# A change to a kernel

A Trainium2 kernel in raw Bass. Each change is traced through the code before it is run; then its result is given, and at the end why.

## The inputs

From the reference program:

~~~python
D_MODEL = 1024
BATCH = 1
SEQ = 1024
DEPTH = 1
D_MIX = D_MODEL
LRU_WIDTH = D_MIX // 2
LRU_BLOCKS = 8
LRU_BLOCK = LRU_WIDTH // LRU_BLOCKS
CONV_WIDTH = 4
LRU_C = 8.0
ATT_HEAD_DIM = 64
ATT_WIDTH = D_MIX - LRU_WIDTH
ATT_HEADS = ATT_WIDTH // (2 * ATT_HEAD_DIM)
ATT_V_DIM = 2 * ATT_HEAD_DIM
Q_BLOCK = 128
ROPE_THETA = 10000.0
D_FF = 4 * D_MODEL
NORM_EPS = 1e-6
IN_COLS = 2 * LRU_WIDTH + 3 * ATT_WIDTH
kernel_name = "hymba_style_rglru_diffattn_layer"
_drawn_inputs = setup_inputs
def setup_inputs(seed: int = 0) -> dict:
    key = jax.random.key(seed)
    ks = jax.random.split(key, 24)
    f32 = jnp.float32
    L = DEPTH
    def nrm(k, shape, scale):
        return jax.random.normal(k, shape, f32) * scale
    def gain(k, n):
        return 1.0 + 0.02 * jax.random.normal(k, (L, n), f32)
    u = jax.random.uniform(ks[10], (L, LRU_WIDTH), f32, 0.9, 0.999)
    a0 = u ** (1.0 / LRU_C)
    lru_lambda = jnp.log(a0) - jnp.log1p(-a0)
    return {
        "x": jax.random.normal(ks[0], (BATCH, SEQ, D_MODEL), f32),
        "norm_mix_pre": gain(ks[1], D_MODEL),
        "w_in": nrm(ks[2], (L, D_MODEL, IN_COLS), D_MODEL ** -0.5),
        "conv_w": nrm(ks[3], (L, CONV_WIDTH, LRU_WIDTH), CONV_WIDTH ** -0.5),
        "conv_b": nrm(ks[4], (L, LRU_WIDTH), 0.01),
        "w_gate_a": nrm(ks[5], (L, LRU_BLOCKS, LRU_BLOCK, LRU_BLOCK), LRU_BLOCK ** -0.5),
        "b_gate_a": nrm(ks[6], (L, LRU_WIDTH), 0.01),
        "w_gate_x": nrm(ks[7], (L, LRU_BLOCKS, LRU_BLOCK, LRU_BLOCK), LRU_BLOCK ** -0.5),
        "b_gate_x": nrm(ks[8], (L, LRU_WIDTH), 0.01),
        "lru_lambda": lru_lambda,
        "lambda_q1": nrm(ks[11], (L, ATT_HEAD_DIM), 0.1),
        "lambda_k1": nrm(ks[12], (L, ATT_HEAD_DIM), 0.1),
        "lambda_q2": nrm(ks[13], (L, ATT_HEAD_DIM), 0.1),
        "lambda_k2": nrm(ks[14], (L, ATT_HEAD_DIM), 0.1),
        "att_head_norm": gain(ks[15], ATT_V_DIM),
        "w_out": nrm(ks[16], (L, D_MIX, D_MODEL), D_MIX ** -0.5),
        "norm_mix_post": gain(ks[17], D_MODEL),
        "norm_mlp_pre": gain(ks[18], D_MODEL),
        "w_up": nrm(ks[19], (L, D_MODEL, D_FF), D_MODEL ** -0.5),
        "w_down": nrm(ks[20], (L, D_FF, D_MODEL), D_FF ** -0.5),
        "norm_mlp_post": gain(ks[21], D_MODEL),
    }
def setup_inputs(seed=0):
    import zlib
    import numpy as np
    out = dict(_drawn_inputs(seed))
    spreads = {}
    factors = {'b_gate_a': 64.0,
     'b_gate_x': 64.0,
     'att_head_norm': 4.179,
     'norm_mix_post': 10.267,
     'norm_mlp_pre': 40.568,
     'norm_mlp_post': 54.55,
     'conv_b': 5.164}
    for name, (base, spread) in spreads.items():
        noise = np.random.default_rng([zlib.crc32(name.encode()), seed]).standard_normal(out[name].shape)
        drawn = base * np.exp(spread * noise) if base else spread * noise
        out[name] = __import__('jax').numpy.asarray(drawn.astype(out[name].dtype))
    for name, factor in factors.items():
        out[name] = (out[name] * factor).astype(out[name].dtype)
    return out
~~~

## The kernel

This version passes the check below. Parts that the changes do not touch are left out, as marked.

~~~python
import math
from contextlib import ExitStack
import numpy as np
import concourse.bass as bass
from concourse import mybir
F32 = mybir.dt.float32
F32R = mybir.dt.float32r
ACT = mybir.ActivationFunctionType
ALU = mybir.AluOpType
AX = mybir.AxisListType
P = 128
D = 1024
T = 1024
KC = D // P
TT = T // P
HALF = 512
LRU = D // 2
LC = LRU // P
HEADS = 4
FF = 4 * D
TAPS = 4
EPS = 1e-6
LAM_INIT = 0.8 - 0.6 * math.exp(-0.3 * 0)
Q_SCALE = 64 ** -0.5
LRU_C = 8.0
GELU_A = 0.044715
GELU_S = 2.0 * math.sqrt(2.0 / math.pi)
MASKED = -1e30
N_LRU = 2 * LC
N_V = 4
N_QK = 2 * HEADS
N_OUT = 8
P_V = N_LRU
P_QK = P_V + N_V
P_OUT = P_QK + N_QK
P_UP = P_OUT + N_OUT
GROUPS = FF // (2 * P)
PIECES = P_UP + 4 * GROUPS
C_GPRE, C_GMLP = 0, KC
C_CONVW = 2 * KC
C_CONVB = C_CONVW + TAPS * LC
C_BA = C_CONVB + LC
C_BX = C_BA + LC
C_LAM = C_BX + LC
C_HEADG = C_LAM + LC
NCOLS = C_HEADG + 1
def build(nc, x, weights, gate_weights, columns, lam_rows, post_gains, rope, constants, y_spill, out):
    with ExitStack() as ctx:
        ctx.enter_context(nc.allow_non_contiguous_dma(reason="small parameters"))
        base = (nc.sbuf_base + 63) // 64 * 64
        KB = 1024
# ... lines 52 to 57 left out
        def sb(name, shape, dt, offset):
            return nc.alloc_sbuf_tensor_at(name, shape, dt, offset=offset)
# ... lines 60 to 62 left out
        yacc = [sb("yacc0", [P, 4, D], F32, at_x + 16 * KB), sb("yacc1", [P, 4, D], F32, at_x + 48 * KB)]
# ... lines 64 to 66 left out
        u_t = sb("u_t", [P, LC, T], F32, at_y)
# ... lines 68 to 72 left out
        x_sb = sb("x_sb", [P, TT, D], F32, at_v)
        vh = sb("vh", [P, TT, HALF], F32R, at_v)
        vl = sb("vl", [P, TT, HALF], F32R, at_v + 16 * KB)
        h_sb = sb("h_sb", [P, TT, D], F32, at_v)
        raw = [sb(f"raw{s}", [P, D], F32, at_w + 4 * s * KB) for s in range(2)]
        wh = [sb(f"wh{s}", [P, D], F32R, at_w + (8 + 4 * s) * KB) for s in range(2)]
        wl = [sb(f"wl{s}", [P, D], F32R, at_w + (16 + 4 * s) * KB) for s in range(2)]
# ... lines 80 to 100 left out
        g_out = sb("g_out", [P, D], F32, at_w)
        out_junk = sb("out_junk", [P, D], F32, at_w + 4 * KB)
        small_at = [at_c]
        def small(name, shape, dt=F32):
            t = sb(name, shape, dt, small_at[0])
            n = 4
            for s in shape[1:]:
                n *= s
            small_at[0] += (n + 31) // 32 * 32
            assert small_at[0] <= nc.sbuf_usable_end
            return t
        ident = small("ident", [P, P])
        ident_r = small("ident_r", [P, P], F32R)
        mask_r = small("mask_r", [P, P], F32R)
        ones = small("ones", [P, P])
        cols = small("cols", [P, NCOLS])
        spl = small("spl", [P, 2, LC])
        tiny = small("tiny", [P, 6, LC])
        lam_e = small("lam_e", [P, 4])
        mean_sq = small("mean_sq", [P, 4, TT])
        var = small("var", [P, TT])
        root = small("root", [P, TT])
        t1 = small("t1", [P, TT])
        t2 = small("t2", [P, TT])
        rstd = small("rstd", [P, 4, TT])
        head_gain = small("head_gain", [P, 1])
# ... lines 127 to 135 left out
        lam_raw = sb("lam_raw", [P, 4, 64], F32, at_s + 18 * KB)
        mask_raw = sb("mask_raw", [P, P], F32, at_s + 19 * KB)
        pair = [ctx.enter_context(nc.psum_tensor(f"pair{j}", [P, 2 * HALF], F32)) for j in range(4)]
        def bank(b):
            return pair[b // 2][:, HALF * (b % 2):HALF * (b % 2) + HALF]
        def sem(name):
            return ctx.enter_context(nc.semaphore(name))
        x_loaded = [sem(f"x_loaded{i}") for i in range(4)]
        small_loaded = sem("small_loaded")
        gates_loaded = sem("gates_loaded")
        raw_loaded = [sem(f"raw_loaded{s}") for s in range(2)]
        w_hi = sem("w_hi")
        w_lo = sem("w_lo")
        piece_used = sem("piece_used")
        const_ready = sem("const_ready")
        lam_step = sem("lam_step")
        act_step = sem("act_step")
        dve_step = sem("dve_step")
        dve_chain = sem("dve_chain")
        conv_step = sem("conv_step")
        gelu_step = sem("gelu_step")
        scan_step = sem("scan_step")
        rope_step = sem("rope_step")
        squares = sem("squares")
        var_ready = sem("var_ready")
        root_ready = sem("root_ready")
        scaled = sem("scaled")
        tr_done = sem("tr_done")
        tr_hi = sem("tr_hi")
        tr_lo = sem("tr_lo")
        lru_copied = sem("lru_copied")
# ... lines 167 to 229 left out
        down_done = sem("down_done")
        y_added = sem("y_added")
        fin_sq = sem("fin_sq")
        fin_var = sem("fin_var")
        fin_root = sem("fin_root")
        g_out_loaded = sem("g_out_loaded")
        fin_done = sem("fin_done")
        stored = sem("stored")
        block = ctx.enter_context(nc.Block())
        def mm3(pe, o, a_hi, a_lo, b_hi, b_lo, first, last):
            pe.matmul(o, a_hi, b_hi, start=first, stop=False)
            pe.matmul(o, a_hi, b_lo, start=False, stop=False)
            return pe.matmul(o, a_lo, b_hi, start=False, stop=last)
        def groups_upto(s):
            return sum(n % TT // 4 + 1 for n in range(s + 1))
        def pieces_of(t):
            return t[:, :].rearrange("p (k c) -> p k c", c=P)
        @block.sync
        def _(sp):
            for i in range(4):
                sp.dma_start(x_sb[:, 2 * i:2 * i + 2, :],
                             x[0].rearrange("(t p) d -> p t d", p=P)[:, 2 * i:2 * i + 2, :]).then_inc(x_loaded[i], 16)
            for s in range(2):
                sp.dma_start(raw[s][:, :], weights[s]).then_inc(raw_loaded[s], 16)
            with sp.Fori(0, PIECES // 2 - 1) as i:
                for s in range(2):
                    sp.wait_ge(w_lo, 2 * i + s + 1)
                    sp.dma_start(raw[s][:, :], weights[2 * i + s + 2]).then_inc(raw_loaded[s], 16)
            sp.wait_ge(w_lo, PIECES)
            sp.dma_start(g_out[:, :], post_gains[1].partition_broadcast(P)).then_inc(g_out_loaded, 16)
            for t in range(TT):
                sp.wait_ge(fin_done, t + 1)
                sp.dma_start(out[0, P * t:P * t + P, :], h_sb[:, t, :]).then_inc(stored, 16)
            sp.wait_ge(stored, 16 * TT)
        @block.gpsimd
        def _(pool):
            pool.dma_start(cols[:, :], columns).then_inc(small_loaded, 16)
            pool.dma_start(ident[:, :], constants[0]).then_inc(small_loaded, 16)
            pool.dma_start(mask_raw[:, :], constants[1]).then_inc(small_loaded, 16)
            pool.dma_start(lam_raw[:, :, :], lam_rows.partition_broadcast(P)).then_inc(small_loaded, 16)
            pool.wait_ge(tr_done, 16)
            pool.dma_start(gw_raw[:, :, :, :], gate_weights).then_inc(gates_loaded, 16)
            for c in range(LC):
                pool.wait_ge(lru_done, c + 1)
                pool.dma_start(y_spill[c], lru_y[:, :]).then_inc(lru_spilled, 16)
            pool.wait_ge(lru_spilled, 16 * LC)
            pool.dma_start(cos_t[:, :, :], rope).then_inc(rope_loaded, 16)
            pool.wait_ge(scores, 2 * 8 * HEADS)
            pool.dma_start(lru_raw[:, :, :], y_spill.rearrange("c p t -> p c t")).then_inc(lru_back, 16)
            pool.wait_ge(spread_done, 2 * HEADS)
            pool.dma_start(g_post[:, :], post_gains[0].partition_broadcast(P)).then_inc(g_post_loaded, 16)
            for t in range(TT):
                if t >= 2:
                    pool.wait_ge(h_done, t - 1)
                pool.dma_start(x_re[:, t % 2, :], x[0, P * t:P * t + P, :]).then_inc(x_back[t % 2], 16)
            pool.wait_ge(tr_done, 32)
            nc.gpsimd.memset(yacc[0][:, :, :], 0.0).then_inc(acc_zero, 1)
            nc.gpsimd.memset(yacc[1][:, :, :], 0.0).then_inc(acc_zero, 1)
        @block.tensor
        def _(pe):
            def transposes(src, round_):
                for hf in range(2):
                    pe.wait_ge(scaled if round_ == 0 else hm_scaled, 4 * (hf + 1))
                    for k in range(KC):
                        n = 16 * round_ + 8 * hf + k
                        if n % 16 >= 8:
                            pe.wait_ge(tr_lo, n - 7)
                        for t in range(4):
                            mm = pe.transpose(bank(k)[:, P * t:P * t + P],
                                              src[:, 4 * hf + t, P * k:P * k + P], ident[:, :])
                        mm.then_inc(tr_done, 1)
            def feature_piece(slot, out_pair, rh, rl):
                for hf in range(2):
                    o = out_pair[:, HALF * hf:HALF * hf + HALF]
                    for k in range(KC):
                        cols_ = slice(HALF * hf, HALF * hf + HALF)
                        mm = mm3(pe, o, pieces_of(wh[slot])[:, k, :], pieces_of(wl[slot])[:, k, :],
                                 rh[:, k, cols_], rl[:, k, cols_], k == 0, k == KC - 1)
                    yield mm
# ... lines 309 to 316 left out
                        mm = mm3(pe, bank(t), xh[:, k, tok], xl[:, k, tok], wh[slot][:, w_cols],
                                 wl[slot][:, w_cols], k == 0, k == KC - 1)
                        if k == KC - 1:
                            mm.then_inc(out_bank, 1)
                if j < KC // 2 - 1:
                    mm.then_inc(piece_used, 1)
            pe.wait_ge(small_loaded, 64)
            transposes(x_sb, 0)
            with pe.Fori(0, LC) as c:
                for s in range(2):
                    pe.wait_ge(w_lo, 2 * c + s + 1)
                    if s == 0:
                        pe.wait_ge(tr_lo, 16)
# ... lines 330 to 341 left out
            for j in range(N_V):
                pe.wait_ge(w_lo, P_V + j + 1)
                token_piece(j % 2, j, False)
            with pe.Fori(0, HEADS) as h:
                for s in range(2):
                    pe.wait_ge(w_lo, 2 * h + P_QK + s + 1)
                    if s == 0:
                        pe.wait_ge(v_lo, TT // 2)
# ... lines 350 to 378 left out
            def transpose_step(s):
                i = s % TT
                pe.wait_ge(w_done, s + 1)
                for b in range(i // 4 + 1):
                    g = groups_before[0]
                    if g >= 2:
                        pe.wait_ge(wt_lo, g - 1)
                    for kb in range(4 * b, min(4 * b + 4, i + 1)):
                        mm = pe.transpose(bank(4 + g % 2)[:, P * (kb - 4 * b):P * (kb - 4 * b) + P],
                                          probs[:, s % 2, 0, P * kb:P * kb + P], ident[:, :])
                    mm.then_inc(wt_done, 1)
                    groups_before[0] += 1
# ... lines 391 to 406 left out
            def sumsq_step(j):
                pe.wait_ge(o_squared, j + 1)
                for i in range(2):
                    col = 2 * j + i
                    mm = pe.matmul(bank(7)[:, col:col + 1], o_sq[:, j % 2, P * i:P * i + P], ones[:, 0:1],
                                   start=True, stop=True)
                mm.then_inc(sumsq_done, 1)
# ... lines 414 to 435 left out
            for j in range(N_OUT):
                pe.wait_ge(w_lo, P_OUT + j + 1)
                token_piece(j % 2, j % 4, j >= 4)
            pe.wait_ge(y_copied, 2 * TT)
            transposes(hm_s, 1)
            def up(g2):
                for cc in range(2):
                    f = g2 + cc
                    if isinstance(g2, int) and g2 == 0:
                        pe.wait_ge(w_lo, P_UP + cc + 1)
                    else:
                        pe.wait_ge(w_lo, 2 * g2 + (P_UP - 2) + cc + 1)
                    n = 0
                    for mm in feature_piece(cc, pair[cc], yh, yl):
                        mm.then_inc(up_done, 1)
                        n += 1
            def up_waits(g2):
                pe.wait_ge(relu_done, 2 * g2)
            def down(g, par, wait_piece):
                pe.wait_ge(act_lo, 4 * g + 4)
                pe.wait_ge(w_lo, wait_piece)
                for t in range(TT):
                    if t >= 2:
                        pe.wait_ge(y_added, 8 * g + t - 1)
                    elif not (isinstance(g, int) and g == 0):
                        pe.wait_ge(y_added, 8 * g + t - 1)
                    tok = slice(P * t, P * t + P)
                    for hf in range(2):
                        o = pair[2 + t % 2][:, HALF * hf:HALF * hf + HALF]
                        for cc in range(2):
                            a = 2 * par + cc
                            mm = mm3(pe, o, xh[:, a, tok], xl[:, a, tok],
                                     wdh[:, cc, HALF * hf:HALF * hf + HALF],
                                     wdl[:, cc, HALF * hf:HALF * hf + HALF], cc == 0, cc == 1)
                    mm.then_inc(down_done, 1)
            pe.wait_ge(tr_lo, 32)
            up(0)
# ... lines 473 to 475 left out
            with pe.Fori(0, (GROUPS - 2) // 2) as i:
                for par in range(2):
                    g = 2 * i + par + 1
                    up_waits(2 * g + 2)
                    up(2 * g + 2)
                    down(g, 1 - par, 4 * g + P_UP + 6)
            down(GROUPS - 1, (GROUPS - 1) % 2, PIECES)
        @block.scalar
        def _(act):
            def hi(p, dst, slot_wait=None):
                s = slot_wait[2]
                act.wait_ge(raw_loaded[s], slot_wait[3])
                if slot_wait[0] is not None:
                    act.wait_ge(slot_wait[0], slot_wait[1])
                act.activation(dst, raw[s][:, :], ACT.Copy).then_inc(w_hi, 1)
            def hi_early(p):
                free = None if p < 2 else p - 1
                hi(p, wh[p % 2][:, :], (piece_used if free else None, free, p % 2, 16 * (p // 2 + 1)))
            act.wait_ge(small_loaded, 64)
            act.activation(ident_r[:, :], ident[:, :], ACT.Copy)
            act.activation(mask_r[:, :], mask_raw[:, :], ACT.Copy).then_inc(act_step, 1)
            hi_early(0)
            hi_early(1)
            for t in range(TT):
                if t % 2 == 0:
                    act.wait_ge(x_loaded[t // 2], 16)
                if t >= 2:
                    act.wait_ge(squares, t - 1)
                act.activation(u_t[:, t % 2, :], x_sb[:, t, :], ACT.Square,
                               accum_out=mean_sq[:, 0, t:t + 1]).then_inc(squares, 1)
                if t % 4 == 3:
                    act.wait_ge(var_ready, t // 4 + 1)
                    act.activation(root[:, t - 3:t + 1], var[:, t - 3:t + 1], ACT.Sqrt).then_inc(root_ready, 1)
            def split_hi(n0, dst, gain0):
                for hf in range(2):
                    for k in range(KC):
                        n = n0 + 8 * hf + k
                        act.wait_ge(tr_done, n + 1)
                        act.activation(dst[:, k, HALF * hf:HALF * hf + HALF], bank(k), ACT.Copy,
                                       scale=cols[:, gain0 + k:gain0 + k + 1]).then_inc(tr_hi, 1)
            split_hi(0, xh, C_GPRE)
            act.wait_ge(lam_step, 1)
            act.activation(lam_e[:, 2:4], lam_e[:, 0:2], ACT.Exp)
            act.activation(tiny[:, 1, :], tiny[:, 0, :], ACT.Exp, scale=-1.0).then_inc(act_step, 1)
            act.wait_ge(gates_loaded, 16)
            act.wait_ge(dve_step, 1)
            for c in range(LC):
                act.wait_ge(piece_used, 2 * c + 1)
                act.activation(u_t[:, c, :], pair[0][:, :], ACT.Copy).then_inc(lru_copied, 1)
                hi(None, wh[0][:, :], (piece_used, 2 * c + 1, 0, 16 * c + 32))
                act.wait_ge(conv_done, c + 1)
                act.activation(gwh[:, :, :], gw_raw[:, c, :, :], ACT.Copy)
                act.activation(xch[:, :], xc_t[:, c, :], ACT.Copy).then_inc(xc_hi, 1)
                act.wait_ge(piece_used, 2 * c + 2)
                act.activation(gel[:, c, :], pair[1][:, :], ACT.Copy).then_inc(lru_copied, 1)
                act.wait_ge(lru_copied, 2 * c + 2)
                act.wait_ge(gelu_done, c)
                act.activation(lru_g[:, :], gel[:, c, :], ACT.Square).then_inc(gelu_sq, 1)
                hi(None, wh[1][:, :], (piece_used, 2 * c + 2, 1, 16 * c + 32))
                act.wait_ge(gates_done, 2 * c + 1)
                act.activation(dec[:, c, :], pair[2][:, :], ACT.Sigmoid,
                               bias=cols[:, bass.ds(c + C_BA, 1)]).then_inc(sig_done, 1)
                act.wait_ge(gates_done, 2 * c + 2)
                act.wait_ge(ix_done, c)
                act.activation(lru_a[:, :], pair[3][:, :], ACT.Sigmoid,
                               bias=cols[:, bass.ds(c + C_BX, 1)]).then_inc(sig_done, 1)
                act.wait_ge(gelu_in, c + 1)
                act.activation(lru_g[:, :], lru_g[:, :], ACT.Sigmoid, scale=GELU_S).then_inc(gelu_sig, 1)
                act.wait_ge(sig_done, 2 * c + 2)
                act.activation(u_t[:, c, :], dec[:, c, :], ACT.Tanh,
# ... lines 546 to 584 left out
            def exp_step(s):
                i = s % TT
                for m in range(2):
                    act.wait_ge(maxed, 2 * s + m + 1)
                    if s >= 2:
                        act.wait_ge(wt_done, groups_upto(s - 2))
                    act.activation(probs[:, s % 2, m, 0:P * (i + 1)], pair[m][:, 0:P * (i + 1)], ACT.Exp,
                                   bias=negmax[:, s % 2, m:m + 1],
                                   accum_out=denom[:, s % 2, m:m + 1]).then_inc(exped, 1)
            def wt_hi_step(p):
                i, j = p % TT, p // 2
                th = xl[:, 0:2, :].rearrange("p a (b q) -> p (a b) q", q=2 * P) if j % 2 == 0 else wt2h
                for b in range(i // 4 + 1):
                    act.wait_ge(wt_done, seen[0] + 1)
                    if j >= 2:
                        act.wait_ge(pv_done, j - 1)
                    nb = min(4, i + 1 - 4 * b)
                    act.activation(th[:, 4 * b:4 * b + nb, P * (p % 2):P * (p % 2) + P],
                                   bank(4 + seen[0] % 2)[:, 0:P * nb].rearrange("p (k q) -> p k q", q=P),
                                   ACT.Copy).then_inc(wt_hi, 1)
                    seen[0] += 1
            def o_step(j):
                h, jj = divmod(j, TT // 2)
                q = slice(2 * P * jj, 2 * P * jj + 2 * P)
                act.wait_ge(pv_done, j + 1)
                act.activation(o_raw[:, 2 * h, q], bank(6)[:, 0:2 * P], ACT.Copy).then_inc(o_copied, 1)
                act.wait_ge(o_copied, j + 1)
                if j >= 2:
                    act.wait_ge(sumsq_done, j - 1)
                act.activation(o_sq[:, j % 2, :], o_raw[:, 2 * h, q], ACT.Square).then_inc(o_squared, 1)
# ... lines 615 to 657 left out
            split_hi(16, yh, C_GMLP)
            def act_unit(g, par, cc, hf):
                n = 4 * g + 2 * cc + hf
                act.wait_ge(up_done, n + 1)
                if not (isinstance(g, int) and g == 0 and cc == 0):
                    act.wait_ge(act_lo, n - 1)
                act.activation(relu[:, hf, :], bank(2 * cc + hf), ACT.Relu).then_inc(relu_done, 1)
                act.wait_ge(relu_done, n + 1)
                act.activation(xh[:, 2 * par + cc, HALF * hf:HALF * hf + HALF], relu[:, hf, :],
                               ACT.Square).then_inc(act_hi, 1)
            def act_group(g, par, up_next, down_next):
                for cc in range(2):
                    act_unit(g, par, cc, 0)
                    act_unit(g, par, cc, 1)
                    if up_next:
                        hi(None, wh[cc][:, :], (up_done, 4 * g + 2 * cc + 2, cc, 32 * g + 16 * (P_UP // 2 + 2)))
                for cc in range(2):
                    late = 2 if up_next else 0
                    w = (None, None) if isinstance(g, int) and g == 0 else (down_done, 8 * g)
                    hi(None, wdh[:, cc, :], (*w, cc, 32 * g + 16 * (P_UP // 2 + 2 + late // 2)))
            act.wait_ge(h_done, TT)
            act.wait_ge(h_squared, TT)
            act_group(0, 0, True, True)
            with act.Fori(0, (GROUPS - 2) // 2) as i:
                for par in range(2):
                    act_group(2 * i + par + 1, 1 - par, True, True)
            act_group(GROUPS - 1, (GROUPS - 1) % 2, False, True)
            act.wait_ge(w_lo, PIECES)
            for t in range(TT):
                act.wait_ge(y_added, 8 * (GROUPS - 1) + t + 1)
                act.wait_ge(fin_sq, t)
                act.activation(out_junk[:, :], yacc[t // 4][:, t % 4, :], ACT.Square,
                               accum_out=mean_sq[:, 3, t:t + 1]).then_inc(fin_sq, 1)
                act.wait_ge(fin_var, t + 1)
                act.activation(root[:, t:t + 1], var[:, t:t + 1], ACT.Sqrt).then_inc(fin_root, 1)
        @block.vector
        def _(dve):
            chain = [0]
            def link(ins):
                chain[0] += 1
                ins.then_inc(dve_chain, 1)
                dve.wait_ge(dve_chain, chain[0])
            def lo(dst, src_hi, s, n):
                dve.wait_ge(w_hi, n)
                dve.tensor_tensor(dst, raw[s][:, :], src_hi.bitcast(F32), ALU.subtract).then_inc(w_lo, 1)
            def lo_early(p):
                lo(wl[p % 2][:, :], wh[p % 2][:, :], p % 2, p + 1)
            def rsqrt_pre(sums, v, n, signal):
                dve.tensor_scalar(v, sums, 1.0 / n, EPS, ALU.mult, ALU.add).then_inc(signal, 1)
            def rsqrt_post(v, r, a, b, result, signal=None):
                link(dve.reciprocal(a, r))
                link(dve.tensor_tensor(b, v, a, ALU.mult))
                link(dve.scalar_tensor_tensor(b, b, -0.5, a, ALU.mult, ALU.mult))
                ins = dve.scalar_tensor_tensor(result, b, 1.5, a, ALU.add, ALU.mult)
                ins.then_inc(signal, 1) if signal else link(ins)
            dve.memset(ones[:, :], 1.0).then_inc(const_ready, 1)
            dve.wait_ge(small_loaded, 64)
            link(dve.tensor_scalar(head_gain[:, :], cols[:, C_HEADG:C_HEADG + 1], 1.0 - LAM_INIT, None, ALU.mult))
            link(dve.tensor_scalar(tiny[:, 2, :], cols[:, C_LAM:C_LAM + LC], -1.0, None, ALU.mult))
            link(dve.tensor_tensor(tiny[:, 0, :], tiny[:, 2, :], cols[:, C_LAM:C_LAM + LC], ALU.max))
            for m in range(2):
                link(dve.tensor_tensor(lam_raw[:, 2 * m, :], lam_raw[:, 2 * m, :], lam_raw[:, 2 * m + 1, :], ALU.mult))
                link(dve.tensor_reduce(lam_e[:, m:m + 1], lam_raw[:, 2 * m, :], AX.X, ALU.add))
            dve.tensor_scalar(tiny[:, 2, :], tiny[:, 2, :], 0.0, None, ALU.max).then_inc(lam_step, 1)
            lo_early(0)
            lo_early(1)
            for gq in range(2):
                sl = slice(4 * gq, 4 * gq + 4)
                dve.wait_ge(squares, 4 * gq + 4)
                rsqrt_pre(mean_sq[:, 0, sl], var[:, sl], D, var_ready)
                dve.wait_ge(root_ready, gq + 1)
                rsqrt_post(var[:, sl], root[:, sl], t1[:, sl], t2[:, sl], rstd[:, 0, sl])
                for t in range(4 * gq, 4 * gq + 4):
                    dve.tensor_scalar(x_sb[:, t, :], x_sb[:, t, :], rstd[:, 0, t:t + 1], None,
                                      ALU.mult).then_inc(scaled, 1)
            def split_lo(n0, dst_h, dst_l, gain0):
                for hf in range(2):
                    for k in range(KC):
                        cols_ = slice(HALF * hf, HALF * hf + HALF)
                        dve.wait_ge(tr_hi, n0 + 8 * hf + k + 1)
                        dve.scalar_tensor_tensor(dst_l[:, k, cols_], bank(k), cols[:, gain0 + k:gain0 + k + 1],
                                                 dst_h[:, k, cols_].bitcast(F32), ALU.mult,
                                                 ALU.subtract).then_inc(tr_lo, 1)
            split_lo(0, xh, xl, C_GPRE)
            dve.wait_ge(act_step, 2)
            dve.wait_ge(lam_step, 1)
            link(dve.tensor_tensor(lam_e[:, 0:1], lam_e[:, 2:3], lam_e[:, 3:4], ALU.subtract))
            link(dve.tensor_scalar(lam_e[:, 1:2], lam_e[:, 0:1], -1.0, -LAM_INIT, ALU.mult, ALU.add))
            e_, z_, z2, acc = tiny[:, 1, :], tiny[:, 3, :], tiny[:, 4, :], tiny[:, 5, :]
            link(dve.tensor_scalar(z_, e_, 2.0, None, ALU.add))
            link(dve.reciprocal(acc, z_))
# ... lines 749 to 756 left out
            link(dve.tensor_scalar(spl[:, 0, :], acc, LRU_C, None, ALU.mult))
            dve.tensor_scalar(spl[:, 1, :], acc, -LRU_C, None, ALU.mult).then_inc(dve_step, 1)
            with dve.Fori(0, LC) as c:
                dve.wait_ge(lru_copied, 2 * c + 1)
# ... lines 761 to 830 left out
            def combine_step(p):
                keys = slice(0, P * (p % TT + 1))
                dve.wait_ge(exped, 2 * p + 2)
                link(dve.reciprocal(recip[:, :], denom[:, p % 2, :]))
                link(dve.tensor_scalar(probs[:, p % 2, 1, keys], probs[:, p % 2, 1, keys], recip[:, 1:2],
                                       lam_e[:, 1:2], ALU.mult, ALU.mult))
                dve.scalar_tensor_tensor(probs[:, p % 2, 0, keys], probs[:, p % 2, 0, keys], recip[:, 0:1],
                                         probs[:, p % 2, 1, keys], ALU.mult, ALU.add).then_inc(w_done, 1)
            def max_step(s):
                for m in range(2):
                    dve.wait_ge(scores, 2 * s + m + 1)
                    dve.tensor_reduce(negmax[:, s % 2, m:m + 1], pair[m][:, 0:P * (s % TT + 1)], AX.X, ALU.max,
                                      negate=True).then_inc(maxed, 1)
# ... lines 844 to 867 left out
            def diagonals(h):
                if h >= 2:
                    dve.wait_ge(spread_done, 2 * (h - 1))
                for t in range(TT):
                    ins = dve.tensor_scalar(diag[:, h % 2, P * t:P * t + P], ident[:, :],
                                            hrstd[:, TT * h + t:TT * h + t + 1], None, ALU.mult)
                ins.then_inc(diag_done, 1)
# ... lines 875 to 914 left out
            def act_unit(g, par, cc, hf):
                n = 4 * g + 2 * cc + hf
                dve.wait_ge(act_hi, n + 1)
                dve.tensor_tensor(relu[:, hf, :], relu[:, hf, :], relu[:, hf, :], ALU.mult).then_inc(relu_sq, 1)
                dve.wait_ge(relu_sq, n + 1)
                tok = slice(HALF * hf, HALF * hf + HALF)
                dve.tensor_tensor(xl[:, 2 * par + cc, tok], relu[:, hf, :], xh[:, 2 * par + cc, tok].bitcast(F32),
                                  ALU.subtract).then_inc(act_lo, 1)
            def sums(g):
                for t in range(TT):
                    dve.wait_ge(down_done, 8 * g + t + 1)
                    y = yacc[t // 4][:, t % 4, :]
                    dve.tensor_tensor(y, y, pair[2 + t % 2][:, :], ALU.add).then_inc(y_added, 1)
            def act_group(g, par, up_next):
                for cc in range(2):
                    act_unit(g, par, cc, 0)
                    act_unit(g, par, cc, 1)
                    if up_next:
                        lo(wl[cc][:, :], wh[cc][:, :], cc, 4 * g + P_UP + 2 + cc + 1)
            def down_lo(g, up_next):
                for cc in range(2):
                    lo(wdl[:, cc, :], wdh[:, cc, :], cc, 4 * g + P_UP + (4 if up_next else 2) + cc + 1)
# ... lines 937 to 943 left out
                    sums(g - 1)
                    down_lo(g, True)
            act_group(GROUPS - 1, (GROUPS - 1) % 2, False)
            sums(GROUPS - 2)
            down_lo(GROUPS - 1, False)
            dve.wait_ge(g_out_loaded, 16)
            for t in range(TT):
                dve.wait_ge(down_done, 8 * (GROUPS - 1) + t + 1)
                y = yacc[t // 4][:, t % 4, :]
                dve.tensor_tensor(y, y, pair[2 + t % 2][:, :], ALU.add).then_inc(y_added, 1)
                dve.wait_ge(fin_sq, t + 1)
                c1 = slice(t, t + 1)
                rsqrt_pre(mean_sq[:, 3, c1], var[:, c1], D, fin_var)
                dve.wait_ge(fin_root, t + 1)
                rsqrt_post(var[:, c1], root[:, c1], t1[:, c1], t2[:, c1], rstd[:, 3, c1])
                link(dve.scalar_tensor_tensor(y, y, rstd[:, 3, c1], g_out[:, :], ALU.mult, ALU.mult))
                dve.tensor_tensor(h_sb[:, t, :], h_sb[:, t, :], y, ALU.add).then_inc(fin_done, 1)
def row_pieces(w, n_cols):
    r = D // n_cols
    w = w.reshape(-1, r, P, w.shape[1] // n_cols, n_cols)
    return w.transpose(3, 0, 2, 1, 4).reshape(-1, P, D)
def column_pieces(w):
    return w.reshape(KC, P, -1, P).transpose(2, 1, 0, 3).reshape(-1, P, D)
# ... lines 967 to 972 left out
    down = w_down.reshape(GROUPS, 2, P, D)
# ... lines 974 to 980 left out
def lay_out_gates(wa, wx):
    g = np.zeros((P, LC, 2, P), np.float32)
    for n, w in enumerate((wa, wx)):
        for c in range(LC):
            for b in range(2):
                g[64 * b:64 * b + 64, c, n, 64 * b:64 * b + 64] = w[2 * c + b]
    return g
def lay_out_columns(i):
    def col(v):
        return np.asarray(v).reshape(-1, P).T
    c = [col(i["norm_mix_pre"][0]), col(i["norm_mlp_pre"][0])]
    c += [col(i["conv_w"][0][k]) for k in range(TAPS)]
    c += [col(i["conv_b"][0]), col(i["b_gate_a"][0]), col(i["b_gate_x"][0]), col(i["lru_lambda"][0]),
          col(i["att_head_norm"][0])]
    return np.ascontiguousarray(np.concatenate(c, 1))
def rope_tables():
    half = np.float32(32)
    freqs = np.float32(10000.0) ** (-np.arange(32, dtype=np.float32) / half)
    ang = np.arange(T, dtype=np.float32)[:, None] * freqs[None, :]
    cos, sin = np.cos(ang).T, np.sin(ang).T
    return np.stack([np.concatenate([cos] * 4), np.concatenate([-sin, sin] * 2)], 1).astype(np.float32)
def kernel(**inputs):
# ... lines 1003 to 1018 left out
    args = [nc.dram_tensor(n, a.shape, mybir.dt.from_np(a.dtype), kind="ExternalInput").ap()
            for n, a in arrays.items()]
    spill = nc.dram_tensor("y_spill", (LC, P, T), F32, kind="Internal").ap()
    out = nc.dram_tensor("out", (1, T, D), F32, kind="ExternalOutput").ap()
# ... lines 1023 to 1025 left out
~~~

## The check

Each version is built for the chip and then run in the instruction-level simulator with its race detector on. The run must end, and the outputs must be finite and agree with the reference within bounds. A version can fail by a data race, a semaphore race, a deadlock, NaN or inf, wrong values, a read of memory that it has not written, or a refusal by the build. The simulator fills memory that was never written with NaN and refuses most reads of bytes that still belong to an earlier tile.

## Change 1, to the kernel above

~~~diff
--- before.py
+++ after.py
@@ -142,6 +142,7 @@
             return ctx.enter_context(nc.semaphore(name))
         x_loaded = [sem(f"x_loaded{i}") for i in range(4)]
         small_loaded = sem("small_loaded")
+        ident_loaded = sem("ident_loaded")
         gates_loaded = sem("gates_loaded")
         raw_loaded = [sem(f"raw_loaded{s}") for s in range(2)]
         w_hi = sem("w_hi")
@@ -157,6 +158,7 @@
         scan_step = sem("scan_step")
         rope_step = sem("rope_step")
         squares = sem("squares")
+        squares_v = sem("squares_v")
         var_ready = sem("var_ready")
         root_ready = sem("root_ready")
         scaled = sem("scaled")
@@ -233,6 +235,7 @@
         fin_var = sem("fin_var")
         fin_root = sem("fin_root")
         g_out_loaded = sem("g_out_loaded")
+        fin_scaled = sem("fin_scaled")
         fin_done = sem("fin_done")
         stored = sem("stored")
         block = ctx.enter_context(nc.Block())
@@ -242,6 +245,9 @@
             return pe.matmul(o, a_lo, b_hi, start=False, stop=last)
         def groups_upto(s):
             return sum(n % TT // 4 + 1 for n in range(s + 1))
+        def last_pair(t):
+            return (2 + t) % 4
+        final = [(0, 1), (2, 3), (4, 5), (6,), (7,)]
         def pieces_of(t):
             return t[:, :].rearrange("p (k c) -> p k c", c=P)
         @block.sync
@@ -263,8 +269,6 @@
             sp.wait_ge(stored, 16 * TT)
         @block.gpsimd
         def _(pool):
-            pool.dma_start(cols[:, :], columns).then_inc(small_loaded, 16)
-            pool.dma_start(ident[:, :], constants[0]).then_inc(small_loaded, 16)
             pool.dma_start(mask_raw[:, :], constants[1]).then_inc(small_loaded, 16)
             pool.dma_start(lam_raw[:, :, :], lam_rows.partition_broadcast(P)).then_inc(small_loaded, 16)
             pool.wait_ge(tr_done, 16)
@@ -285,6 +289,10 @@
             pool.wait_ge(tr_done, 32)
             nc.gpsimd.memset(yacc[0][:, :, :], 0.0).then_inc(acc_zero, 1)
             nc.gpsimd.memset(yacc[1][:, :, :], 0.0).then_inc(acc_zero, 1)
+            for t in range(TT):
+                pool.wait_ge(fin_scaled, t + 1)
+                nc.gpsimd.tensor_tensor(h_sb[:, t, :], h_sb[:, t, :], yacc[t // 4][:, t % 4, :],
+                                        ALU.add).then_inc(fin_done, 1)
         @block.tensor
         def _(pe):
             def transposes(src, round_):
@@ -320,7 +328,7 @@
                             mm.then_inc(out_bank, 1)
                 if j < KC // 2 - 1:
                     mm.then_inc(piece_used, 1)
-            pe.wait_ge(small_loaded, 64)
+            pe.wait_ge(ident_loaded, 32)
             transposes(x_sb, 0)
             with pe.Fori(0, LC) as c:
                 for s in range(2):
@@ -451,17 +459,20 @@
                         n += 1
             def up_waits(g2):
                 pe.wait_ge(relu_done, 2 * g2)
-            def down(g, par, wait_piece):
+            def down(g, par, wait_piece, last=False):
                 pe.wait_ge(act_lo, 4 * g + 4)
                 pe.wait_ge(w_lo, wait_piece)
                 for t in range(TT):
-                    if t >= 2:
+                    if last and t >= 2:
+                        if t >= 4:
+                            pe.wait_ge(y_added, 8 * g + t - 3)
+                    elif t >= 2:
                         pe.wait_ge(y_added, 8 * g + t - 1)
                     elif not (isinstance(g, int) and g == 0):
                         pe.wait_ge(y_added, 8 * g + t - 1)
                     tok = slice(P * t, P * t + P)
                     for hf in range(2):
-                        o = pair[2 + t % 2][:, HALF * hf:HALF * hf + HALF]
+                        o = pair[last_pair(t) if last else 2 + t % 2][:, HALF * hf:HALF * hf + HALF]
                         for cc in range(2):
                             a = 2 * par + cc
                             mm = mm3(pe, o, xh[:, a, tok], xl[:, a, tok],
@@ -479,7 +490,7 @@
                     up_waits(2 * g + 2)
                     up(2 * g + 2)
                     down(g, 1 - par, 4 * g + P_UP + 6)
-            down(GROUPS - 1, (GROUPS - 1) % 2, PIECES)
+            down(GROUPS - 1, (GROUPS - 1) % 2, PIECES, last=True)
         @block.scalar
         def _(act):
             def hi(p, dst, slot_wait=None):
@@ -491,21 +502,23 @@
             def hi_early(p):
                 free = None if p < 2 else p - 1
                 hi(p, wh[p % 2][:, :], (piece_used if free else None, free, p % 2, 16 * (p // 2 + 1)))
-            act.wait_ge(small_loaded, 64)
-            act.activation(ident_r[:, :], ident[:, :], ACT.Copy)
-            act.activation(mask_r[:, :], mask_raw[:, :], ACT.Copy).then_inc(act_step, 1)
-            hi_early(0)
-            hi_early(1)
+            act.dma_start(ident[:, :], constants[0]).then_inc(ident_loaded, 16)
+            act.dma_start(cols[:, :], columns).then_inc(ident_loaded, 16)
+            n_sq = 0
             for t in range(TT):
-                if t % 2 == 0:
-                    act.wait_ge(x_loaded[t // 2], 16)
-                if t >= 2:
-                    act.wait_ge(squares, t - 1)
-                act.activation(u_t[:, t % 2, :], x_sb[:, t, :], ACT.Square,
-                               accum_out=mean_sq[:, 0, t:t + 1]).then_inc(squares, 1)
-                if t % 4 == 3:
+                if t % 4 < 3:
+                    if t % 2 == 0:
+                        act.wait_ge(x_loaded[t // 2], 16)
+                    if n_sq >= 2:
+                        act.wait_ge(squares, n_sq - 1)
+                    act.activation(u_t[:, n_sq % 2, :], x_sb[:, t, :], ACT.Square,
+                                   accum_out=mean_sq[:, 0, t:t + 1]).then_inc(squares, 1)
+                    n_sq += 1
+                else:
                     act.wait_ge(var_ready, t // 4 + 1)
                     act.activation(root[:, t - 3:t + 1], var[:, t - 3:t + 1], ACT.Sqrt).then_inc(root_ready, 1)
+            hi_early(0)
+            act.wait_ge(ident_loaded, 32)
             def split_hi(n0, dst, gain0):
                 for hf in range(2):
                     for k in range(KC):
@@ -514,6 +527,10 @@
                         act.activation(dst[:, k, HALF * hf:HALF * hf + HALF], bank(k), ACT.Copy,
                                        scale=cols[:, gain0 + k:gain0 + k + 1]).then_inc(tr_hi, 1)
             split_hi(0, xh, C_GPRE)
+            hi_early(1)
+            act.wait_ge(small_loaded, 32)
+            act.activation(ident_r[:, :], ident[:, :], ACT.Copy)
+            act.activation(mask_r[:, :], mask_raw[:, :], ACT.Copy).then_inc(act_step, 1)
             act.wait_ge(lam_step, 1)
             act.activation(lam_e[:, 2:4], lam_e[:, 0:2], ACT.Exp)
             act.activation(tiny[:, 1, :], tiny[:, 0, :], ACT.Exp, scale=-1.0).then_inc(act_step, 1)
@@ -683,13 +700,16 @@
                     act_group(2 * i + par + 1, 1 - par, True, True)
             act_group(GROUPS - 1, (GROUPS - 1) % 2, False, True)
             act.wait_ge(w_lo, PIECES)
-            for t in range(TT):
-                act.wait_ge(y_added, 8 * (GROUPS - 1) + t + 1)
-                act.wait_ge(fin_sq, t)
-                act.activation(out_junk[:, :], yacc[t // 4][:, t % 4, :], ACT.Square,
-                               accum_out=mean_sq[:, 3, t:t + 1]).then_inc(fin_sq, 1)
-                act.wait_ge(fin_var, t + 1)
-                act.activation(root[:, t:t + 1], var[:, t:t + 1], ACT.Sqrt).then_inc(fin_root, 1)
+            for n, tiles in enumerate(final):
+                for t in tiles:
+                    act.wait_ge(y_added, 8 * (GROUPS - 1) + t + 1)
+                    if t >= 1:
+                        act.wait_ge(fin_sq, t)
+                    act.activation(out_junk[:, :], yacc[t // 4][:, t % 4, :], ACT.Square,
+                                   accum_out=mean_sq[:, 3, t:t + 1]).then_inc(fin_sq, 1)
+                ts = slice(tiles[0], tiles[-1] + 1)
+                act.wait_ge(fin_var, n + 1)
+                act.activation(root[:, ts], var[:, ts], ACT.Sqrt).then_inc(fin_root, 1)
         @block.vector
         def _(dve):
             chain = [0]
@@ -711,19 +731,15 @@
                 ins = dve.scalar_tensor_tensor(result, b, 1.5, a, ALU.add, ALU.mult)
                 ins.then_inc(signal, 1) if signal else link(ins)
             dve.memset(ones[:, :], 1.0).then_inc(const_ready, 1)
-            dve.wait_ge(small_loaded, 64)
-            link(dve.tensor_scalar(head_gain[:, :], cols[:, C_HEADG:C_HEADG + 1], 1.0 - LAM_INIT, None, ALU.mult))
-            link(dve.tensor_scalar(tiny[:, 2, :], cols[:, C_LAM:C_LAM + LC], -1.0, None, ALU.mult))
-            link(dve.tensor_tensor(tiny[:, 0, :], tiny[:, 2, :], cols[:, C_LAM:C_LAM + LC], ALU.max))
-            for m in range(2):
-                link(dve.tensor_tensor(lam_raw[:, 2 * m, :], lam_raw[:, 2 * m, :], lam_raw[:, 2 * m + 1, :], ALU.mult))
-                link(dve.tensor_reduce(lam_e[:, m:m + 1], lam_raw[:, 2 * m, :], AX.X, ALU.add))
-            dve.tensor_scalar(tiny[:, 2, :], tiny[:, 2, :], 0.0, None, ALU.max).then_inc(lam_step, 1)
-            lo_early(0)
-            lo_early(1)
             for gq in range(2):
                 sl = slice(4 * gq, 4 * gq + 4)
-                dve.wait_ge(squares, 4 * gq + 4)
+                dve.wait_ge(x_loaded[2 * gq + 1], 16)
+                t = 4 * gq + 3
+                dve.tensor_tensor_reduce(out=u_t[:, 2 + gq, :], in0=x_sb[:, t, :], in1=x_sb[:, t, :], scale=1.0,
+                                         scalar=0.0, op0=ALU.mult, op1=ALU.add,
+                                         accum_out=mean_sq[:, 0, t:t + 1]).then_inc(squares_v, 1)
+                dve.wait_ge(squares_v, gq + 1)
+                dve.wait_ge(squares, 3 * gq + 3)
                 rsqrt_pre(mean_sq[:, 0, sl], var[:, sl], D, var_ready)
                 dve.wait_ge(root_ready, gq + 1)
                 rsqrt_post(var[:, sl], root[:, sl], t1[:, sl], t2[:, sl], rstd[:, 0, sl])
@@ -738,7 +754,18 @@
                         dve.scalar_tensor_tensor(dst_l[:, k, cols_], bank(k), cols[:, gain0 + k:gain0 + k + 1],
                                                  dst_h[:, k, cols_].bitcast(F32), ALU.mult,
                                                  ALU.subtract).then_inc(tr_lo, 1)
+            lo_early(0)
+            dve.wait_ge(ident_loaded, 32)
             split_lo(0, xh, xl, C_GPRE)
+            lo_early(1)
+            dve.wait_ge(small_loaded, 32)
+            link(dve.tensor_scalar(head_gain[:, :], cols[:, C_HEADG:C_HEADG + 1], 1.0 - LAM_INIT, None, ALU.mult))
+            link(dve.tensor_scalar(tiny[:, 2, :], cols[:, C_LAM:C_LAM + LC], -1.0, None, ALU.mult))
+            link(dve.tensor_tensor(tiny[:, 0, :], tiny[:, 2, :], cols[:, C_LAM:C_LAM + LC], ALU.max))
+            for m in range(2):
+                link(dve.tensor_tensor(lam_raw[:, 2 * m, :], lam_raw[:, 2 * m, :], lam_raw[:, 2 * m + 1, :], ALU.mult))
+                link(dve.tensor_reduce(lam_e[:, m:m + 1], lam_raw[:, 2 * m, :], AX.X, ALU.add))
+            dve.tensor_scalar(tiny[:, 2, :], tiny[:, 2, :], 0.0, None, ALU.max).then_inc(lam_step, 1)
             dve.wait_ge(act_step, 2)
             dve.wait_ge(lam_step, 1)
             link(dve.tensor_tensor(lam_e[:, 0:1], lam_e[:, 2:3], lam_e[:, 3:4], ALU.subtract))
@@ -947,17 +974,25 @@
             sums(GROUPS - 2)
             down_lo(GROUPS - 1, False)
             dve.wait_ge(g_out_loaded, 16)
-            for t in range(TT):
-                dve.wait_ge(down_done, 8 * (GROUPS - 1) + t + 1)
-                y = yacc[t // 4][:, t % 4, :]
-                dve.tensor_tensor(y, y, pair[2 + t % 2][:, :], ALU.add).then_inc(y_added, 1)
-                dve.wait_ge(fin_sq, t + 1)
-                c1 = slice(t, t + 1)
-                rsqrt_pre(mean_sq[:, 3, c1], var[:, c1], D, fin_var)
-                dve.wait_ge(fin_root, t + 1)
-                rsqrt_post(var[:, c1], root[:, c1], t1[:, c1], t2[:, c1], rstd[:, 3, c1])
-                link(dve.scalar_tensor_tensor(y, y, rstd[:, 3, c1], g_out[:, :], ALU.mult, ALU.mult))
-                dve.tensor_tensor(h_sb[:, t, :], h_sb[:, t, :], y, ALU.add).then_inc(fin_done, 1)
+            def finish(n):
+                tiles = final[n]
+                ts = slice(tiles[0], tiles[-1] + 1)
+                dve.wait_ge(fin_sq, tiles[-1] + 1)
+                rsqrt_pre(mean_sq[:, 3, ts], var[:, ts], D, fin_var)
+                dve.wait_ge(fin_root, n + 1)
+                rsqrt_post(var[:, ts], root[:, ts], t1[:, ts], t2[:, ts], rstd[:, 3, ts])
+                for t in tiles:
+                    y = yacc[t // 4][:, t % 4, :]
+                    dve.scalar_tensor_tensor(y, y, rstd[:, 3, t:t + 1], g_out[:, :], ALU.mult,
+                                             ALU.mult).then_inc(fin_scaled, 1)
+            for n, tiles in enumerate(final):
+                for t in tiles:
+                    dve.wait_ge(down_done, 8 * (GROUPS - 1) + t + 1)
+                    y = yacc[t // 4][:, t % 4, :]
+                    dve.tensor_tensor(y, y, pair[last_pair(t)][:, :], ALU.add).then_inc(y_added, 1)
+                if n >= 1:
+                    finish(n - 1)
+            finish(len(final) - 1)
 def row_pieces(w, n_cols):
     r = D // n_cols
     w = w.reshape(-1, r, P, w.shape[1] // n_cols, n_cols)
~~~

### Trace

1. The hunks, in order.
- New semaphores `ident_loaded`, `squares_v` and `fin_scaled`, the map `last_pair(t)`, and the list `final`.
- Pool loses the `cols` and `ident` loads and gains eight final adds into `h_sb` that signal `fin_done`.
- PE waits on `ident_loaded` 32. The last `down` walks all four PSUM pairs with later waits.
- Act issues the `ident` and `cols` DMAs, squares six tiles instead of eight, and runs `hi_early(0)` after the squares. `hi_early(1)`, `ident_r` and `mask_r` follow `split_hi`. The final root runs per entry of `final`.
- DVE squares tiles 3 and 7, moves the lambda setup behind `split_lo`, and finishes tiles by group with a one-group lag.

2. Are `ident` and `cols` loaded before every read? Both DMAs add 16 to `ident_loaded`, and every wait on it is for 32. That is the full count of both, which the Trainium skill's DMA page requires ("only the full 16 means all data landed"). PE waits 32 before its transposes, act before `split_hi`, and DVE before `split_lo`. The later reads of `cols` in the `head_gain` and `tiny` chain follow on DVE. Closed by these waits.

3. Does `small_loaded` still match? Two pool DMAs remain, `mask_raw` and `lam_raw`, which give 32. Act waits 32 before it reads `mask_raw`, and DVE waits 32 before it reads `lam_raw`. No printed wait for 64 remains.

4. The squares.
- Act at t=0 has `n_sq` 0 and writes `u_t[0]`. At t=1 it writes `u_t[1]`. At t=2 it waits `x_loaded[1]` and `squares` 1 and writes slot 0.
- At t=3 it waits `var_ready` 1.
- At t=4, `n_sq` is 3: it waits `squares` 2, whose writer last used slot 1. At t=5 it waits 3, and at t=6 it waits 4 and `x_loaded[3]`. The total is 6.
- DVE waits for `squares` at 3 and 6, which agrees.
- DVE reads tile 3 after `x_loaded[1]` and tile 7 after `x_loaded[3]`. It writes junk to `u_t[2]` and `u_t[3]`, away from act's slots.

5. Is DVE's own accumulator read too early? `rsqrt_pre` reads `mean_sq[:, 0, 3]`. `dve.wait_ge(squares_v, gq + 1)` stands between them, so the same-engine stale read that the skill's VectorE page describes cannot occur. The in-place scale of `x_sb[:, 3]` comes after the same wait. Tiles 0 to 2 are scaled after `squares` 3, so act has finished reading them.

6. Is `tensor_tensor_reduce` legal? Its operands are fp32 in SBUF, both inputs are the same tile with the same start partition, and the output has the same shape. Multiply, then add from 0.0 with scale 1.0, gives the sum of squares. The Trainium skill does not say how the builder treats this call, so a small doubt stays.

7. Can startup deadlock?
- Act reaches `hi_early(0)` after two `var_ready` waits. DVE supplies those from x loads, `squares`, its own increments and, for the second, act's `root_ready` 1, which act raises after the first.
- DVE then waits `w_hi` 1 in `lo_early(0)`, which act supplies before `split_hi`.
- PE needs `scaled` 4 and 8, given earlier. Its second half waits `tr_lo` n-7, which `split_lo` gives as act gives `tr_hi`.
- Then act does `hi_early(1)` and DVE waits `w_hi` 2.
- Act waits `small_loaded`, raises `act_step` to 1, and waits `lam_step`. DVE raises `lam_step` and then waits `act_step` 2. There is no cycle.
- SP reloads `raw[0]` at `w_lo` 1 and `raw[1]` at `w_lo` 2, after the reads.

8. Is `dve_chain` still in step for the loops? The moved block holds the same links (3 plus 2 times 2), and all of them stay before the first `Fori`. The count on entry to that loop is unchanged.

9. What protected `lam_raw` and `mask_raw` before? The old `tr_done` 16 implied that DVE had consumed `lam_raw`, since the setup preceded `scaled`. It is now read after `split_lo`, while pool loads `gw_raw` as soon as `tr_done` is 16. If `gw_raw` covered `at_s + 18 KB` to `at_s + 19.5 KB`, this would be a race. The placement of `gw_raw` is in a part left out. Its wait on `tr_done` 16 fits a place over `x_sb`, freed by the transposes, but that is not shown. The other printed LRU writes by act follow `act.wait_ge(dve_step, 1)`, which comes after the lambda reads and after act's own `mask_raw` read with `act_step` waited by DVE. This stays open as the main risk.

10. Is `mask_r` or `ident_r` used by PE before it is written? Both now come before act's gate work. DVE's `act_step` 2 and `dve_step` follow, and PE's attention comes after pieces that depend on them. Closed for the printed lines.

11. The last `down`, g = GROUPS-1. Pairs for t=0..7 are 2,3,0,1,2,3,0,1.
- t=0 waits `y_added` 8g-1: the previous group's t=6 on pair 2 has been read.
- t=1 waits 8g, so pair 3 is free.
- t=2 and t=3 take pairs 0 and 1 without a wait of their own. Those held the last `up`, read by act's Relu. `pe.wait_ge(act_lo, 4 * g + 4)` is met only after all four units pass `relu_done`, `act_hi` and `relu_sq`, so the reads are over.
- t=4 waits 8g+1 (t=0 summed, pair 2), t=5 waits 8g+2, t=6 waits 8g+3 (pair 0), and t=7 waits 8g+4 (pair 1).
- Each wait names the last reader of that pair. DVE reads `pair[last_pair(t)]`, the same map. No bank is shared between a writer and a reader.

12. Final order.
- DVE sums 0,1; then 2,3; then `finish(0)` waits `fin_sq` 2. Act has squared 0 and 1 and waits `fin_var` 1, which `finish(0)` gives. `fin_root` 1 returns.
- Middle: DVE sums 4,5, then `finish(1)` waits `fin_sq` 4. Act squared 2 and 3 after the first root.
- Last: sum 6 and `finish(2)` with `fin_sq` 6; sum 7 and `finish(3)` with 7; `finish(4)` with 8 and `fin_root` 5.
- PE needs only `y_added`, which each sum gives. No cycle.

13. Are the DVE reads of `y` and `rstd` safe? `y_added` is waited by act, and its `fin_sq` is waited by DVE, so both the sum and act's read are complete before the in-place scale. The last `rsqrt_post` instruction is linked, so `rstd` is visible. The `var`, `root` and `t1` slices are distinct per group.

14. Are the pool adds legal and ordered? `h_sb` and `yacc` are SBUF fp32, so the GpSimd ban on PSUM is not met. `pool.wait_ge(fin_scaled, t + 1)` orders them after the scale of tile t, and DVE's clock there covers the older `h_sb` accesses. SP stores tile t at `fin_done` t+1. All operands of the adds and of the `yacc` memsets before them start at partition 0, so each Q7 core works on its own partitions and the Q7 cross-core hazard is absent.

15. Are `out_junk` and `g_out` still safe? Act waits `w_lo` PIECES before writing over `raw[1]`. `out_junk` is rewritten only after `fin_sq` t. DVE waits `g_out_loaded`.

16. Weighing. Every printed count agrees. The riskiest new access is the unguarded PE write to pairs 0 and 1 at t=2 and 3, closed by `act_lo` 4g+4. What remains is the unseen placement of `gw_raw` against `lam_raw`, and the acceptance of `tensor_tensor_reduce`. The forecast is a pass.

Verdict before the run: it passes the check (chance of passing: 77 in 100).

### Result

The version passed the check.

## Why change 1 passed

A near version failed with a semaphore race:

~~~text
SemaphoreRace: DVE (I-4417) increments semaphore 110:w_lo from 2 to 3 and is not ordered after SP (I-5553)'s wait for it >= 2, which can be met by Pool (I-184) (incremented it to 2) and also by this update: on hardware the wait may pass after either.
~~~

From that version to this one:

~~~diff
--- before.py
+++ after.py
@@ -272,8 +272,4 @@
             pool.dma_start(mask_raw[:, :], constants[1]).then_inc(small_loaded, 16)
             pool.dma_start(lam_raw[:, :, :], lam_rows.partition_broadcast(P)).then_inc(small_loaded, 16)
-            for p in range(2):
-                pool.wait_ge(w_hi, p + 1)
-                nc.gpsimd.tensor_tensor(wl[p][:, :], raw[p][:, :], wh[p][:, :].bitcast(F32),
-                                        ALU.subtract).then_inc(w_lo, 1)
             pool.wait_ge(tr_done, 16)
             pool.dma_start(gw_raw[:, :, :, :], gate_weights).then_inc(gates_loaded, 16)
@@ -523,5 +519,4 @@
                     act.activation(root[:, t - 3:t + 1], var[:, t - 3:t + 1], ACT.Sqrt).then_inc(root_ready, 1)
             hi_early(0)
-            hi_early(1)
             act.wait_ge(ident_loaded, 32)
             def split_hi(n0, dst, gain0):
@@ -533,4 +528,5 @@
                                        scale=cols[:, gain0 + k:gain0 + k + 1]).then_inc(tr_hi, 1)
             split_hi(0, xh, C_GPRE)
+            hi_early(1)
             act.wait_ge(small_loaded, 32)
             act.activation(ident_r[:, :], ident[:, :], ACT.Copy)
@@ -759,6 +755,8 @@
                                                  dst_h[:, k, cols_].bitcast(F32), ALU.mult,
                                                  ALU.subtract).then_inc(tr_lo, 1)
+            lo_early(0)
             dve.wait_ge(ident_loaded, 32)
             split_lo(0, xh, xl, C_GPRE)
+            lo_early(1)
             dve.wait_ge(small_loaded, 32)
             link(dve.tensor_scalar(head_gain[:, :], cols[:, C_HEADG:C_HEADG + 1], 1.0 - LAM_INIT, None, ALU.mult))
~~~

The place where this could most easily have broken is `w_lo`. SP reloads the slots after `sp.wait_ge(w_lo, 2 * i + s + 1)`, so at i=0, s=1 it waits for 2.

The third increment does not depend on that wait. Act's `hi(None, wh[0][:, :], (piece_used, 2 * c + 1, 0, 16 * c + 32))` needs `raw_loaded[0]` at 32. SP issues that load after the wait for 1.

In the near version Pool made increments 1 and 2, and DVE made 2 to 3. The message names exactly this: SP's wait for 2 "can be met by Pool (I-184)" and also by DVE (I-4417), with no order between wait and update.

Here the Pool subtractions are gone. `lo_early(0)` and `lo_early(1)` stand on DVE ahead of its loop, so every printed increment of `w_lo` comes from `lo` on DVE. The third then follows the second on one in-order queue (the skill's VectorE pages), and the checker accepts that though DVE still does not wait for SP. The rule about two different incrementers comes from the message. The passing kernel before the change also had both calls on DVE.

Which piece I-4417 handles is likely the first one in the LRU loop. What the race would do on a chip is not run.

The trace in hindsight. The outcome was reached by tracing values and cycles. Step 7 comes nearest to the fragile place: "SP reloads `raw[0]` at `w_lo` 1 and `raw[1]` at `w_lo` 2". It checks that the reads are over, but never asks which engines increment `w_lo`, so the semaphore-race risk was not closed. Steps 11 and 12 recount correctly: pairs 2,3,0,1,2,3,0,1, waits from 8g-1 to 8g+4, and five groups with `fin_sq` at 2, 4, 6, 7, 8.

Step 9 left the placement of `gw_raw` open, on lines left out. Step 10 on PE's later pieces and step 14 on older `h_sb` accesses also lean on unseen lines. The pass settles these doubts, and step 6's doubt about `tensor_tensor_reduce`, for the build and the simulator only.

To carry over. When work that increments a counting semaphore moves to another engine, list every incrementer of it, and for each wait check that an increment from a different engine beyond the awaited value is ordered after that wait or after the increments that the wait counted.
